# A change to a kernel

A Trainium2 kernel in raw Bass. Each change is traced through the code before it is run; then its result is given, and at the end why.

## The inputs

From the reference program:

~~~python
D_MODEL = 1024
BATCH = 1
SEQ = 128
DEPTH = 1
DEC_BATCH = 1
DEC_SEQ = 128
PAST_LEN = 128
GRID_W = 64
N_HEADS = 8
HEAD_K = D_MODEL // N_HEADS
HEAD_V = D_MODEL // N_HEADS
HGRN_K = N_HEADS * HEAD_K
HGRN_V = N_HEADS * HEAD_V
CHUNK = 16
CONV_DIM = D_MODEL // 2
CONV_WIDTH = 31
N_EXPERTS = 64
N_GROUPS = 8
TOPK_GROUPS = 4
TOP_K = 8
EXPERT_FF = 256
SHARED_FF = 256
ROUTED_SCALE = 2.5
N_MOD = 6
EPS = 1e-6
IN_COLS = 3 * HGRN_K + 2 * HGRN_V + 2 * CONV_DIM + 2 * D_MODEL
kernel_name = 'hybrid_hgrn2_conformer_moe_prefix_diffusion'
_drawn_inputs = setup_inputs
def setup_inputs(seed: int = 0) -> dict:
    key = jax.random.key(seed)
    ks = jax.random.split(key, 32)
    def nrm(k, shape, scale):
        return jax.random.normal(k, shape, jnp.float32) * scale
    d = D_MODEL
    return {
        'x_prompt': nrm(ks[0], (BATCH, SEQ, d), 1.0),
        'x_sample': nrm(ks[1], (DEC_BATCH, DEC_SEQ, d), 1.0),
        'state_hgrn': nrm(ks[2], (DEC_BATCH, DEPTH, 2, N_HEADS, HEAD_K, HEAD_V), 0.3),
        'c': nrm(ks[3], (DEC_BATCH, d), 1.0),
        'c_ctx': nrm(ks[4], (d,), 1.0),
        'w_ada': nrm(ks[5], (DEPTH, d, N_MOD * d), 0.5 * d ** -0.5),
        'b_ada': nrm(ks[6], (DEPTH, N_MOD * d), 0.02),
        'norm1_g': 1.0 + nrm(ks[7], (DEPTH, d), 0.02),
        'w_in': nrm(ks[8], (DEPTH, d, IN_COLS), d ** -0.5),
        'hgrn_lb_logits': nrm(ks[9], (DEPTH, 2, HGRN_K), 0.5),
        'hgrn_norm_g': 1.0 + nrm(ks[10], (DEPTH, HGRN_V), 0.02),
        'w_proj_hgrn': nrm(ks[11], (DEPTH, HGRN_V, d), HGRN_V ** -0.5),
        'conv_dw_w': nrm(ks[12], (DEPTH, CONV_WIDTH, CONV_DIM), CONV_WIDTH ** -0.5),
        'conv_dw_b': nrm(ks[13], (DEPTH, CONV_DIM), 0.02),
        'conv_norm_g': 1.0 + nrm(ks[14], (DEPTH, CONV_DIM), 0.02),
        'conv_norm_b': nrm(ks[15], (DEPTH, CONV_DIM), 0.02),
        'w_proj_conv': nrm(ks[16], (DEPTH, CONV_DIM, d), CONV_DIM ** -0.5),
        'w_out': nrm(ks[17], (DEPTH, d, d), d ** -0.5),
        'norm2_g': 1.0 + nrm(ks[18], (DEPTH, d), 0.02),
        'w_router': nrm(ks[19], (DEPTH, d, N_EXPERTS), d ** -0.5),
        'router_bias': nrm(ks[20], (DEPTH, N_EXPERTS), 0.01),
        'w_expert_gate_up': nrm(ks[21], (DEPTH, N_EXPERTS, d, 2 * EXPERT_FF), d ** -0.5),
        'w_expert_down': nrm(ks[22], (DEPTH, N_EXPERTS, EXPERT_FF, d), EXPERT_FF ** -0.5),
        'w_shared_gate_up': nrm(ks[23], (DEPTH, d, 2 * SHARED_FF), d ** -0.5),
        'w_shared_down': nrm(ks[24], (DEPTH, SHARED_FF, d), SHARED_FF ** -0.5),
        'final_norm_g': 1.0 + nrm(ks[25], (d,), 0.02),
    }
def setup_inputs(seed=0):
    import zlib
    import numpy as np
    out = dict(_drawn_inputs(seed))
    spreads = {}
    factors = {'state_hgrn': 8.0,
     'norm1_g': 2.875,
     'hgrn_norm_g': 6.231,
     'conv_dw_b': 19.177,
     'conv_norm_g': 29.614,
     'conv_norm_b': 37.912,
     'final_norm_g': 7.965,
     'norm2_g': 4.464,
     'router_bias': 3.184}
    for name, (base, spread) in spreads.items():
        noise = np.random.default_rng([zlib.crc32(name.encode()), seed]).standard_normal(out[name].shape)
        drawn = base * np.exp(spread * noise) if base else spread * noise
        out[name] = jnp.asarray(drawn.astype(out[name].dtype))
    for name, factor in factors.items():
        out[name] = (out[name] * factor).astype(out[name].dtype)
    return out
~~~

## The kernel

This version passes the check below. Parts that the changes do not touch are left out, as marked.

~~~python
from contextlib import ExitStack
import concourse.bass as bass
from concourse import mybir
from concourse.alu_op_type import AluOpType as ALU
ACT = mybir.ActivationFunctionType
F32 = mybir.dt.float32
F32R = mybir.dt.float32r
I32 = mybir.dt.int32
U32 = mybir.dt.uint32
AX = mybir.AxisListType.X
P = 128
D = 1024
KD = D // P
NS = 2
T = NS * P
# ... lines 16 to 20 left out
EPS = 1e-6
CW = 31
CC = 4
# ... lines 24 to 61 left out
PLACES = [-16, -8, 152, 160, 168, 112, 120, 88, 16, 24, 80, 144, 32, 40, 48, 0, 8, 72, 56, 96]
EXTRA_PLACES = 12
FINAL_PLACES = (17, 18, 19)
# ... lines 65 to 77 stand in the diff
X_ALL = X_RANK + NR
R_C, R_BADA, R_G1, R_G2, R_HG, R_LB = 0, 16, 64, 72, 80, 88
R_DWB, R_CNG, R_CNB = 104, 108, 112
R_ALL = 116
# ... lines 82 to 88 left out
        self.eng, self.sem, self.n = eng, sem, 0
# ... lines 90 to 93 left out
    def wait(self, n=None):
# ... lines 95 to 98 left out
def build(nc, A, outs):
    y_prompt, y_sample, new_state = outs
    ctx = ExitStack()
    with ctx:
# ... lines 103 to 128 left out
        x_gained = at("x_gained", 152, [P, KD, T])
# ... lines 130 to 138 left out
        consts = at("consts", 189, [P, C_ALL])
        vec = at("vec", 194.5, [P, P])
        small = at("small", 195, [P, 256])
        ones = at("ones", 196, [P, P])
        dw = at("dw", 196.5, [P, CW, CC])
# ... lines 144 to 187 left out
        bank = [pb(f"bank{i}") for i in range(8)]
# ... lines 189 to 192 left out
        gain1 = sm(16, 16)
# ... lines 194 to 196 left out
        csig = sm(80, 16)
        ssq = sm(96, 2)
# ... lines 199 to 203 left out
        mhalf = sm(136, 16)
# ... lines 205 to 207 left out
        b_col = small[0:NE, 166:168]
        u1_bias = sm(168, 8)
        ssqf_h = sm(186, 4)
        ssqf = sm(156, 2)
# ... lines 212 to 218 stand in the diff
        s_init = sem("init_done")
        own_dve, own_act = sem("own_dve"), sem("own_act")
        lb_done, s_u1_rest = sem("lower_bounds_done"), sem("u1_second_half_loaded")
        ssq_ready, rms_ready = sem("ssq_ready"), sem("rms_ready")
        s_pad, part_ready, part_copied = sem("pad_zeroed"), sem("ada_partial"), sem("ada_partial_copied")
        c_sig, c_silu = sem("c_sig"), sem("c_silu")
        xn_done = sem("xn_done")
        mod_ready, mod_done = sem("mod_ready"), sem("mod_done")
        proj_ready = sem("proj_ready")
        act_evac, dve_evac = sem("act_evac"), sem("dve_evac")
# ... lines 229 to 234 left out
        conv_done, mean_ready, cen_done, csq_done = map(sem, ("conv_done", "mean_ready", "centred", "conv_squared"))
        cvar_ready, cms_done, crms_done, cdiag_done = map(sem, ("cvar_ready", "cms_done", "crms_done", "cdiag_done"))
        cb_ready, cn_done, cs_done, cact_done = map(sem, ("conv_bcast_ready", "conv_normed", "conv_sig", "conv_act"))
# ... lines 238 to 240 left out
        o_hi_done, o_lo_done, m_hi_done, m_lo_done = map(sem, ("o_hi_done", "o_lo_done", "merged_hi_done", "merged_lo_done"))
# ... lines 242 to 246 left out
        b_ready, b_copied = map(sem, ("router_shift_ready", "router_shift_copied"))
        lg_done, inv_rms2_done, diag_inv_done = sem("logits_done"), sem("inverse_rms_done"), sem("inverse_rms_diag_done")
        h_hi_done = sem("h2_hi_done")
        sg_ready, sg_done, su_ready, act_s_done = map(sem, ("shared_gate_ready", "shared_silu_done", "shared_up_ready", "shared_act_done"))
# ... lines 251 to 257 left out
        cnt_ready, nx_done, end_ready, oh_done = map(sem, ("count_ready", "nx_done", "end_ready", "onehot_done"))
# ... lines 259 to 262 left out
        built, ga_ready, ga_evac, gbk_ready, gbk_evac = map(sem, ("built", "gather_a", "gather_a_evac", "gather_b", "gather_b_evac"))
# ... lines 264 to 267 left out
        y_done, x2_done, sqf_done, f_ssq, f_rms, out_done, s_out = map(sem, ("y_done", "x2_done", "x2_squared", "final_ssq", "final_rms", "out_done", "stored"))
# ... lines 269 to 313 left out
        def tile_of(name):
            src = blocks[number[name]][1]
# ... lines 316 to 327 left out
            eng.wait_ge(s_chunk[extra_place(b, part, item)], i * 16 + 16 * (LOADS_BEFORE_EXTRAS + 1 - NIT))
        def gu_tile(place):
            return chunk[place][:, :].rearrange("p (k f) -> p k f", k=4)
# ... lines 331 to 344 stand in the diff
                    n_dve += 1
                    fills.append((name, j, dve_evac, n_dve))
        fill_no = {(name, j): n for n, (name, j, _, _) in enumerate(fills)}
        def fill_bank(name, j=0):
            return bank[fill_no[name, j] % 4]
        def released(eng, name):
            if name in split[:apart]:
                eng.wait_ge(w_lo_done, 4 * split.index(name) + 4)
            elif name[:3] == "ada":
                eng.wait_ge(part_ready, ADA.index(int(name[3:])) + 1)
            elif name == "u1":
                eng.wait_ge(u1_part_ready, 1)
            else:
                last = {"pc": ("pc3", 0)}.get(name, (name, 1))
                eng.wait_ge(proj_ready, fill_no[last] + 1)
        def evacuated(eng, name, j=0):
            eng.wait_ge(fills[fill_no[name, j]][2], fills[fill_no[name, j]][3])
        def filled(eng, name, j=0):
            eng.wait_ge(proj_ready, fill_no[name, j] + 1)
# ... lines 364 to 424 left out
        def _(sp):
            def load_block(name):
# ... lines 427 to 429 left out
                ks = slice(0, 4 if name == "u1" else tile_of(name).shape[1])
                sp.dma_start(tile_of(name)[:, ks, :], dict(blocks)[name][:, ks, :]).then_inc(s_w[place[name]], 16)
            def load_part(number, part, e):
                src = dn_src[e] if part == 2 else gu_src[e][:, 4 * part:4 * part + 4, :]
                dst = (dn_tile if part == 2 else gu_tile)(place_of(number))
                sp.dma_start(dst, src).then_inc(s_chunk[place_of(number)], 16)
# ... lines 436 to 438 left out
            for s, x in enumerate((A["x_prompt"], A["x_sample"])):
                sp.dma_start(x_tok[:, s, :], x[0]).then_inc(s_x, 16)
            for name, _ in blocks[:-2]:
                load_block(name)
# ... lines 443 to 449 stand in the diff
                        load_fixed(number)
            filled(sp, "gb1", 1)
            sp.dma_start(s0[:, :, :], A["state_hgrn"][0, 0].rearrange("a h k v -> k (a h) v")).then_inc(s_s0, 16)
            sp.wait_ge(g2_evac, 1)
            sp.dma_start(A["mod_rows"], mod_cols[:, :]).then_inc(s_g2_kept, 16)
            released(sp, "pc")
            sp.dma_start(w_r[:, :, :], A["w_router"][0].rearrange("(k p) e -> p k e", p=P)).then_inc(s_wr, 16)
            sp.dma_start(consts_x[:, :], A["consts_x"]).then_inc(s_wr, 16)
# ... lines 458 to 462 left out
            for number in range(EARLY_CHUNKS, 3 * FIXED):
                if number == 5:
                    sp.wait_ge(o_ready, 4)
                    sp.wait_ge(s_g2_kept, 16)
                    for s in range(NS):
                        sp.dma_start(shift_row[:, s, :].rearrange("p (k c) -> p k c", k=KD), mod_row(0, s)).then_inc(s_s0, 16)
# ... lines 469 to 492 left out
            def load_ranked(place, part, e):
                if part == 2:
                    src, dst = dn_src[bass.ds(e, 1)].rearrange("a p c d -> (a p) c d"), dn_tile(place)
                else:
                    src, dst = gu_src[bass.ds(e, 1)][:, :, 4 * part:4 * part + 4, :].rearrange("a p k f -> (a p) k f"), gu_tile(place)
                sp.dma_start(dst, src).then_inc(s_chunk[place], 16)
            sp.wait_ge(order_done, 1)
            for step in range(FIXED_STEPS, NSTEPS):
                if step == SHARED_STEP:
                    for half in range(2):
                        number = CHUNK_NO["shared gate and up", half]
                        freed(number - NCHUNK)
                        sp.dma_start(gu_tile(place_of(number)), cols(A["w_shared_gate_up"][0], 0)[:, 4 * half:4 * half + 4, :]).then_inc(s_chunk[place_of(number)], 16)
                if step == SHARED_DOWN:
                    number = CHUNK_NO["shared down"]
                    freed(number - NCHUNK)
                    sp.dma_start(dn_tile(place_of(number)), A["w_shared_down"][0].rearrange("(c p) d -> p c d", p=P)).then_inc(s_chunk[place_of(number)], 16)
                experts = []
                for part in range(3):
                    for item in range(ITEMS_OF[step]):
# ... lines 513 to 526 left out
                        for c, loaded_half in enumerate((s_chunk[place_of(number)], s_last_half)):
                            src = dn_src[bass.ds(experts[item], 1)][:, :, c:c + 1, :].rearrange("a p c d -> (a p) c d")
# ... lines 529 to 533 left out
            sp.dma_start(x1_back[:, :, :].rearrange("p k t -> p (k t)"), A["x1"]).then_inc(s_x1_back, 16)
            sp.dma_start(fin_g[:, :], A["final_norm_g"].rearrange("(a d) -> a d", a=1).broadcast_to([P, D])).then_inc(s_x, 16)
# ... lines 536 to 557 left out
        def _(pool):
# ... lines 559 to 562 left out
            nc.gpsimd.memset(mhalf, -0.5).then_inc(s_init, 1)
            nc.gpsimd.memset(ones[:, :], 1.0).then_inc(s_init, 1)
            nc.gpsimd.memset(upad[:, :, :, :], 0.0).then_inc(s_init, 1)
            pool.wait_ge(s_init, 3)
            pool.wait_ge(ssq_ready, 1)
            rsqrt(rms, ssq, 2).then_inc(rms_ready, 1)
            for half in range(2):
                pool.wait_ge(fk_done, 16 + 17 * half)
                c = slice(half * 4 * T, (half * 4 + 4) * T)
                nc.gpsimd.tensor_tensor(k_sum[:, c], qk[:, 2, c], qk[:, 3, c], ALU.add).then_inc(fk_done, 1)
# ... lines 573 to 577 left out
            for j in (1, 2):
# ... lines 579 to 582 left out
                nc.gpsimd.tensor_tensor(sq_sum[:, :], first, tmp[:, j % 2, :], ALU.add).then_inc(sq_summed, 1)
# ... lines 584 to 587 left out
                rsqrt(rmsf[:, s:s + 1], ssqf[:, s:s + 1], 1).then_inc(f_rms, 1)
        @block.scalar
        def _(act):
# ... lines 591 to 620 stand in the diff
            def split_hi(n, quarters):
                loaded(act, split[n])
                for q in quarters:
                    if n not in (0, apart + 1):
                        if split[n - 1][0] == "v" and q < 2:
                            act.wait_ge(w_used, used_by[n - 1] + 1)
                        elif split[n - 1][0] == "v":
                            filled(act, split[n - 1], 1)
                        elif q % 2:
                            filled(act, split[n - 1], q // 2)
                        else:
                            act.wait_ge(w_used, used_by[n - 1] + 1 + q // 2)
                    nc.scalar.activation(part_hi(n, q), tile_of(split[n])[:, :, q * P:(q + 1) * P], ACT.Copy).then_inc(w_hi_done, 1)
            def evacuate_u1(j):
                filled(act, "u1", j)
                for c in range(2):
# ... lines 637 to 650 stand in the diff
            nc.scalar.activation(u1_part[:, :], bank[6][:, :], ACT.Copy).then_inc(u1_part_ready, 1)
            evacuate_u1(1)
            split_hi(0, (2, 3))
            filled(act, "u2", 0)
            split_hi(1, (0, 1))
            act.wait_ge(mod_ready, 3)
            for j in range(2):
                filled(act, "u2", j)
                nc.scalar.activation(tmp[:, j, :], fill_bank("u2", j)[:, :], ACT.Sigmoid).then_inc(act_evac, 1)
# ... lines 660 to 663 left out
            for half in range(2):
                for j in range(2):
                    filled(act, f"q{half}", j)
                    nc.scalar.activation(heads(qk[:, 1, :], half, j), fill_bank(f"q{half}", j)[:, :], ACT.Copy).then_inc(act_evac, 1)
                    split_hi(split.index(f"q{half}") + 1, (2 * j, 2 * j + 1))
                for d, z in enumerate(("zf", "zb")):
                    for j in range(2):
                        filled(act, f"{z}{half}", j)
                        src = fill_bank(f"{z}{half}", j)[:, :]
                        nc.scalar.activation(heads(fg[:, d, :], half, j), src, ACT.Sigmoid)
                        nc.scalar.activation(heads(qk[:, 2 + d, :], half, j), src, ACT.Sigmoid, scale=-1.0).then_inc(act_evac, 1)
# ... lines 675 to 678 left out
                        for hh in range(2):
# ... lines 680 to 682 left out
                            nc.scalar.activation(fg[:, d, c], fg[:, d, c], ACT.Identity, scale=oml[:, i:i + 1], bias=lb[:, i:i + 1]).then_inc(fk_done, 1)
                            nc.scalar.activation(qk[:, 2 + d, c], qk[:, 2 + d, c], ACT.Copy, scale=oml[:, i:i + 1]).then_inc(fk_done, 1)
            def mix_keys(level):
# ... lines 686 to 692 left out
                nc.scalar.activation(dst[:, :, 1, :], halves(qk[:, 3, :], level)[:, :, 1, :], ACT.Copy).then_inc(mix_done, 1)
# ... lines 694 to 696 left out
            for half in range(2):
                for s in range(NS):
                    filled(act, f"v{half}", s)
                    nc.scalar.activation(v_tok[:, s, half * 512:(half + 1) * 512], fill_bank(f"v{half}", s)[:, :], ACT.Copy).then_inc(act_evac, 1)
# ... lines 701 to 705 left out
            act.wait_ge(cen_done, CC)
            nc.scalar.activation(upad_row[:, 0:CC * T], conv[:, :, :].rearrange("p c t -> p (c t)"), ACT.Square).then_inc(csq_done, 1)
# ... lines 708 to 802 left out
            act.dma_start(A["x1"], x_t[:, :, :].rearrange("p k t -> p (k t)")).then_inc(s_x1_kept, 16)
            act.wait_ge(lg_done, 1)
            nc.scalar.activation(score.rearrange("p s e -> p (s e)"), logits, ACT.Sigmoid).then_inc(lg_sig, 1)
            act.wait_ge(inv_rms2_done, 1)
            for s in range(NS):
                nc.scalar.activation(diag_inv[:, s * P:(s + 1) * P], ident, ACT.Copy, scale=inv_rms2[:, s:s + 1]).then_inc(diag_inv_done, 1)
            for j in range(4):
                filled(act, "hr", j)
                s, hf = j // 2, j % 2
                src = fill_bank("hr", j)[:, :].rearrange("t (k p) -> t k p", k=KD)
                ps = slice(64 * hf, 64 * hf + 64)
                nc.scalar.activation(h_hi[:, s, :, ps], src, ACT.Copy, scale=rms2[:, s:s + 1]).then_inc(h_hi_done, 1)
            def gathered(part, n, src=bank[0]):
                act.wait_ge(ga_ready, n)
                nc.scalar.activation(xg[:, 2 * part:2 * part + 2, :].rearrange("p k n -> p (k n)"), src[:, :], ACT.Copy).then_inc(ga_evac, 1)
# ... lines 818 to 820 left out
            def gate(b, n):
# ... lines 822 to 824 left out
                nc.scalar.activation(act_t[:, :, :].rearrange("p c n -> p (c n)"), bank[2 + b][:, 0:2 * P], ACT.Copy).then_inc(t_evac, 1)
# ... lines 826 to 828 left out
            def result_hi(b, n, y_hi=y_hi):
                for h in range(2):
                    act.wait_ge(dn_done, n * 2 + (h + 1))
                    nc.scalar.activation(y_hi[h][:, :], bank[(3 - b, 2 + b)[h]][:, :], ACT.Copy).then_inc(hi_ready, 1)
            for n in range(NSTEPS):
# ... lines 834 to 840 left out
                if n == 0:
                    act.wait_ge(spread2, 1)
                    nc.scalar.activation(inv2[:, :], bank[7][:, 0:T], ACT.Copy).then_inc(inv2_done, 1)
# ... lines 844 to 852 left out
            def final_squares():
                for s in range(NS):
                    for hf in range(2):
# ... lines 856 to 858 left out
                        nc.scalar.activation(fin_sq[:, s, c], fin[:, s, c], ACT.Square, scale=1.0 / 32, accum_out=ssqf_h[:, j:j + 1]).then_inc(sqf_done, 1)
            extras(act, n_extra, lambda: gathered_next(NIT - 1), extra_pair, final_squares)
        @block.vector
# ... lines 862 to 868 stand in the diff
                            vec[:, R_C:R_C + 16].rearrange("p (s k) -> p s k", s=NS), ALU.mult).then_inc(c_silu, 1)
            own.step(V.tensor_tensor(oml, vec[:, R_LB:R_LB + 16], vec[:, R_LB:R_LB + 16], ALU.subtract))
# ... lines 871 to 878 stand in the diff
            def modulation(j0, j1, ready, n):
                dve.wait_ge(mod_ready, ready)
                at_ = ada_sums_at[ready - 1]
                sums = bank[7][:, at_:at_ + 2 * (j1 - j0)].rearrange("p (c i s) -> p s i c", c=4, s=NS)
                for s in range(NS):
                    last = V.tensor_tensor(mod_v[:, j0:j1, s].rearrange("p (i c) -> p i c", c=4), sums[:, s],
                                           vec[:, R_BADA + j0:R_BADA + j1].rearrange("p (i c) -> p i c", c=4), ALU.add)
                    last.then_inc(mod_done, 1)
                dve.wait_ge(mod_done, n)
            def gains(dst, scale, gain):
                g = dst.rearrange("p (k s) -> p k s", s=NS)
                for s in range(NS):
                    own.step(V.scalar_tensor_tensor(g[:, :, s], mod_v[:, scale:scale + 8, s], 1.0, vec[:, gain:gain + 8], ALU.add, ALU.mult))
# ... lines 892 to 895 left out
            for j in (0, 2):
                modulation(8 + 2 * j, 12 + 2 * j, 1 + j // 2, 2 + j)
                for s in range(NS):
# ... lines 899 to 911 stand in the diff
            evacuated(dve, "h3")
            for k in range(KD):
                dve.wait_ge(h1_hi_done, k + 1)
                for s in range(NS):
# ... lines 916 to 922 stand in the diff
                split_lo(1, (2 * j, 2 * j + 1))
                if j == 0:
                    dve.wait_ge(u1_bias_ready, 1)
# ... lines 926 to 928 left out
                for c in range(2):
                    for s in range(NS):
                        uu = upad[:, 2 * j + c, s, PAD:PAD + P]
                        b = 2 * (2 * j + c) + s
# ... lines 933 to 938 stand in the diff
            for w in range(CW):
                if w in before_tap:
                    split_lo(*before_tap[w])
                for c in range(CC):
                    dst = conv[:, c, :].rearrange("p (s t) -> p s t", s=NS)
                    src = upad[:, c, :, w:w + P]
                    tap = dw[:, w, c:c + 1]
                    if w == 0:
                        ins = V.tensor_scalar(dst, src, tap, vec[:, R_DWB + c:R_DWB + c + 1], ALU.mult, ALU.add)
                    else:
                        own.wait(marks[CC * (w - 1) + c])
                        ins = V.scalar_tensor_tensor(dst, src, tap, dst, ALU.mult, ALU.add)
                    if w < CW - 1:
# ... lines 952 to 954 left out
                if w == CW - 4:
                    split_lo(apart, (0, 1))
# ... lines 957 to 963 stand in the diff
                    dve.wait_ge(sc_ready, n + 1)
                    src = bank[4 + n % 2][:, :].rearrange("p (a t) -> p a t", a=4)
                    dst = att[:, 4 * g:4 * g + 4, :]
                    if level < 0:
                        V.copy_predicated(dst, ident.unsqueeze(1).broadcast_to([P, 4, P]).bitcast(U32), src).then_inc(sc_used, 1)
                    else:
                        V.copy_predicated(dst, mask_of[level].bitcast(U32), src).then_inc(sc_used, 1)
# ... lines 971 to 979 left out
            for c in range(CC):
                V.scalar_tensor_tensor(conv[:, c, :], bank[6][:, 0:T], -1.0 / (CC * P), conv[:, c, :], ALU.mult, ALU.add).then_inc(cen_done, 1)
            def og_gate(half):
                for j in range(2):
# ... lines 984 to 989 left out
                    ins.then_inc(dve_evac, 1)
# ... lines 991 to 1098 left out
            for j in range(4):
# ... lines 1100 to 1102 left out
                for kk in range(2):
# ... lines 1104 to 1110 left out
                    for s in range(NS):
                        k = 2 * j + kk
                        dst = x_t[:, k, s * P:(s + 1) * P]
                        src = bank[4][:, s * P:(s + 1) * P] if k == KD - 1 else fill_bank(*key)[:, kk * T + s * P:kk * T + (s + 1) * P]
# ... lines 1115 to 1170 left out
            def h_rest(j):
                dve.wait_ge(h_hi_done, j + 1)
                s, hf = j // 2, j % 2
                src = fill_bank("hr", j)[:, :].rearrange("t (k p) -> t k p", k=KD)
                ps = slice(64 * hf, 64 * hf + 64)
                V.scalar_tensor_tensor(h_lo[:, s, :, ps], src, rms2[:, s:s + 1], h_hi[:, s, :, ps].bitcast(F32), ALU.mult, ALU.subtract).then_inc(dve_evac, 1)
# ... lines 1177 to 1200 left out
            V.tensor_tensor(mask, rep, selm, ALU.not_equal).then_inc(lg_mask, 1)
            filled(dve, "hr", 1)
            h_rest(0)
# ... lines 1204 to 1210 stand in the diff
                h_rest(j)
            def gathered(part, n, src=bank[1]):
                dve.wait_ge(gbk_ready, n)
                V.tensor_copy(xg[:, 2 * part:2 * part + 2, :].rearrange("p k n -> p (k n)"), src[:, :]).then_inc(gbk_evac, 1)
            dve.wait_ge(cnt_ready, 2)
            own.mark(V.scalar_tensor_tensor(key_row[0:NE, :], bank[5][0:NE, 192:192 + NE], 64.0, consts[0:NE, C_KEY:C_KEY + NE], ALU.mult, ALU.add))
            own.step(V.scalar_tensor_tensor(key_col[0:NE, :], bank[5][0:NE, 128:129], 64.0, consts[0:NE, C_KEYCOL:C_KEYCOL + 1], ALU.mult, ALU.add))
            own.step(V.tensor_scalar(above[0:NE, :], key_row[0:NE, :], key_col[0:NE, 0:1], None, ALU.is_gt))
            own.step(V.tensor_reduce(rank_e[0:NE, :], above[0:NE, :], AX, ALU.add))
# ... lines 1220 to 1239 left out
            V.tensor_reduce(nxt[0:NE, 4:5], nxt[0:NE, 0:4], AX, ALU.add).then_inc(nx_done, 1)
# ... lines 1241 to 1250 left out
            def tables():
# ... lines 1252 to 1259 left out
                V.scalar_tensor_tensor(hotb[0:NE, RANKED:NR], hotb[0:NE, RANKED:NR], size[0:NE, 3:4], hot[0:NE, RANKED:NR], ALU.add, ALU.mult).then_inc(oh_done, 1)
# ... lines 1261 to 1343 left out
            def mean_square(s):
                dve.wait_ge(sqf_done, 2 * s + 2)
                V.scalar_tensor_tensor(ssqf[:, s:s + 1], ssqf_h[:, 2 * s:2 * s + 1], EPS, ssqf_h[:, 2 * s + 1:2 * s + 2], ALU.add, ALU.add).then_inc(f_ssq, 1)
            def final_norm(s):
                dve.wait_ge(f_rms, s + 1)
                dve.wait_ge(s_x, 48)
# ... lines 1350 to 1366 left out
        def _(pe):
# ... lines 1368 to 1370 left out
            def open_fill(name, j=0):
                n = fill_no[name, j]
                if n >= 4:
                    pe.wait_ge(fills[n - 4][2], fills[n - 4][3])
                return bank[n % 4]
            pe.wait_ge(s_cst, 16)
# ... lines 1377 to 1383 left out
            def ada_partial(j):
                g = ada_group_of[j]
                first, n = ADA_GROUPS[g]
                arrived(f"ada{ADA[j]}")
                if g >= 2 and j == first:
                    pe.wait_ge(part_copied, g - 1)
                w = tile_of(f"ada{ADA[j]}")
                window = slice(14 - 2 * (j - first), 46 - 2 * (j - first))
                for k in range(KD):
                    q = k % 4
                    ins = mm(bank[4 + g % 2][32 * q:32 * q + 32, :], c_pad[:, k, window], w[:, k, :], start=(j == first and k < 4), stop=(j == first + n - 1 and k >= 4))
                ins.then_inc(part_ready, 1)
            def ada_sums(g):
                pe.wait_ge(part_copied, g + 1)
                n = 2 * ADA_GROUPS[g][1]
                for c in range(4):
                    col = ada_sums_at[g] + c * n
                    ins = mm(bank[7][:, col:col + n], tmp[:, g % 2, c * P:(c + 1) * P], consts[:, C_SUM:C_SUM + n], start=True, stop=True)
                ins.then_inc(mod_ready, 1)
            pe.wait_ge(s_x, 32)
# ... lines 1404 to 1410 stand in the diff
                to_channels((f"h{j}", 0), xn, j).then_inc(proj_ready, 1)
            ada_sums(0)
            for j in range(2, 4):
                to_channels((f"h{j}", 0), xn, j).then_inc(proj_ready, 1)
            def project(name, rhs, kk=KD, parts=range(2), before_k=None, after_k=None):
                arrived(name)
                w = tile_of(name)
                for j in parts:
                    b = open_fill("pc3", 0) if (name, j) == ("pc", 3) else open_fill(name, j)
                    for c in range(2):
                        col = (2 * j + c) * P
                        for k in range(kk):
# ... lines 1423 to 1426 left out
                            ins = mm(b[:, c * T:(c + 1) * T], w[:, k, col:col + P], rhs[:, k, :], start=(k == 0), stop=(k == kk - 1))
                            if k == kk - 1 and c == 1:
                                ins.then_inc(proj_ready, 1)
            def project_parts(name, q):
                n = split.index(name)
                b = open_fill(name, q // 2) if q % 2 == 0 else fill_bank(name, q // 2)
                out = b[:, (q % 2) * T:(q % 2 + 1) * T]
                pe.wait_ge(w_lo_done, 4 * n + q + 1)
                for k in range(KD):
# ... lines 1436 to 1442 stand in the diff
                    ins = mm(out, part_hi(n, q)[:, k, :], h1_lo[:, k, :], start=False, stop=(k == KD - 1))
                ins.then_inc(proj_ready if q % 2 else w_used, 1)
            def project_split(name, x_hi, x_lo, hi_done, lo_done, late=False, after=None):
                n = split.index(name)
                for q in range(4):
                    b = open_fill(name, q // 2) if q % 2 == 0 else fill_bank(name, q // 2)
# ... lines 1449 to 1452 left out
                    for ks in (range(0, 6), range(6, 8)):
                        if late and q == 0:
                            pe.wait_ge(hi_done, 3 + ks[0] // 6)
                            pe.wait_ge(lo_done, 3 + ks[0] // 6)
# ... lines 1457 to 1498 left out
                    ins.then_inc(sc_ready, 1)
            def u1_quarter(q, ks):
# ... lines 1501 to 1507 stand in the diff
                if q % 2 and ks[-1] == KD - 1:
                    ins.then_inc(proj_ready, 1)
            arrived("u1")
            u1_quarter(0, range(0, 4))
            u1_quarter(1, range(0, 4))
            ada_partial(1)
# ... lines 1514 to 1527 stand in the diff
                g = k % 4
                ins = mm(bank[6][32 * g:32 * g + 32, :], shift_pad[:, k, :], tile_of("u1")[:, k, :], start=(k < 4), stop=(k >= 4))
            ins.then_inc(u1_part_ready, 1)
            for name in ("u2", "q0", "zf0", "zb0", "q1", "zf1", "zb1"):
                for q in range(4):
                    project_parts(name, q)
                if name == "u2":
                    pe.wait_ge(u1_part_ready, 2)
                    for c in range(4):
                        ins = mm(bank[6][:, 2 * c:2 * c + 2], u1_part[:, c * P:(c + 1) * P], consts[:, C_SUM:C_SUM + NS], start=True, stop=True)
# ... lines 1538 to 1540 left out
            for level, name in zip(range(-1, LEVELS), ("v0", "v1", "og0", "og1", "ga0", "ga1", "gb0", "gb1")):
# ... lines 1542 to 1555 left out
                if level == -1:
                    pe.wait_ge(conv_done, CC)
                    pe.wait_ge(s_init, 3)
# ... lines 1559 to 1575 left out
            pe.wait_ge(cact_done, CC)
# ... lines 1577 to 1580 left out
            pe.wait_ge(s_s0, 16)
# ... lines 1582 to 1616 left out
            project("pc", conv, kk=CC, parts=(3,))
            for g in range(1, 4):
                heads_to_channels(g)
# ... lines 1620 to 1626 stand in the diff
            project_split("ph1", o_hi, o_lo, o_hi_done, o_lo_done)
            pe.wait_ge(b_copied, 1)
            for s in range(NS):
                ins = mm(bank[6][:, s * NE:(s + 1) * NE], b_col[:, s:s + 1].broadcast_to([NE, P]), consts[0:NE, C_ID:C_ID + NE], start=True, stop=True)
# ... lines 1631 to 1650 left out
            def add_shift(j):
                s, hf = j // 2, j % 2
                pe.wait_ge(diag_inv_done, s + 1)
                mm(by_weight_row(fill_bank("hr", j), 1)[0], diag_inv[:, s * P:(s + 1) * P], shift_row[:, s, hf * 512:(hf + 1) * 512], start=False, stop=True).then_inc(proj_ready, 1)
# ... lines 1655 to 1674 left out
            pe.wait_ge(s_s0, 48)
# ... lines 1676 to 1925 left out
COLUMNS = ["c_ctx", "c", "b_ada", "norm1_g", "norm2_g", "hgrn_norm_g", "hgrn_lb_logits", "conv_dw_b", "conv_norm_g", "conv_norm_b", "conv_dw_w"]
# ... lines 1927 to 1948 left out
def kernel(**inputs):
# ... lines 1950 to 1954 left out
    for name in INPUTS:
        array = np.ascontiguousarray(inputs[name])
        arrays[f"in_{name}"] = array
        aps[name] = nc.dram_tensor(f"in_{name}", array.shape, mybir.dt.from_np(array.dtype), kind="ExternalInput").ap()
    columns = np.concatenate([np.asarray(inputs[name]).reshape(-1, P) for name in COLUMNS])
    arrays["in_columns"] = np.ascontiguousarray(columns.T)
    aps["columns"] = nc.dram_tensor("in_columns", (P, R_ALL + CW * CC), F32, kind="ExternalInput").ap()
    arrays["in_consts"] = constants()
    aps["consts"] = nc.dram_tensor("in_consts", (P, C_ALL), F32, kind="ExternalInput").ap()
    arrays["in_consts_x"] = routing_constants()
    aps["consts_x"] = nc.dram_tensor("in_consts_x", (P, X_ALL), F32, kind="ExternalInput").ap()
    aps["mod_rows"] = nc.dram_tensor("mod_rows_kept", (NS * KD, 2 * P), F32, kind="Internal").ap()
    aps["x1"] = nc.dram_tensor("x1_kept", (P, KD * T), F32, kind="Internal").ap()
# ... lines 1968 to 1972 left out
~~~

## The check

Each version is built for the chip and then run in the instruction-level simulator with its race detector on. The run must end, and the outputs must be finite and agree with the reference within bounds. A version can fail by a data race, a semaphore race, a deadlock, NaN or inf, wrong values, a read of memory that it has not written, or a refusal by the build. The simulator fills memory that was never written with NaN and refuses most reads of bytes that still belong to an earlier tile.

## Change 1, to the kernel above

~~~diff
--- before.py
+++ after.py
@@ -65,13 +65,13 @@
 LOADS_BEFORE_EXTRAS = (len(CHUNK_NO) - EXTRA_PLACES) // NCHUNK + 1
 assert len(RANK_OF) == RANKED and len(CHUNK_NO) == 3 * NE + 3 and len(PLACES) == NCHUNK
 assert len(CHUNK_NO) % NCHUNK >= EXTRA_PLACES
-C_ID, C_MASK = 0, P
+C_ID, C_SUM = 0, P
+C_MASK = C_SUM + 8 * NS
 C_TRI = C_MASK + LEVELS * P
 C_TRIE = C_TRI + P
 C_LT = C_TRIE + NE
 C_ECOL = C_LT + 64
-C_SUM = C_ECOL + 1
-C_KEY = C_SUM + 8 * NS
+C_KEY = C_ECOL + 1
 C_KEYCOL = C_KEY + NE
 C_ALL = C_KEYCOL + 1
 X_IOTA, X_RANK = 0, P + 1
@@ -212,7 +212,7 @@
         rmsf = sm(158, 2)
         nwork = small[0:1, 162:163].bitcast(I32)
         mod_v = mod[:, :, :]
-        s_x, s_cst, s_rows, s_s0, s_wr = map(sem, ("x_and_final_gain_loaded", "identity_loaded", "columns_and_constants_loaded", "s0_then_shift_rows_loaded", "masks_router_and_routing_consts_loaded"))
+        s_x, s_cst, s_rows, s_s0, s_wr = map(sem, ("x_and_final_gain_loaded", "identity_and_sums_loaded", "columns_loaded", "s0_then_shift_rows_loaded", "constants_taps_router_and_routing_consts_loaded"))
         gain1_done, u1_bias_ready, u1_part_ready = map(sem, ("gain1_done", "u1_bias_ready", "u1_bias_rows_made_then_copied"))
         s_w = [sem(f"ring_loaded{i}") for i in range(4)]
         s_chunk = [sem(f"chunk_loaded{i}") for i in range(NCHUNK)]
@@ -331,14 +331,18 @@
         def dn_tile(place):
             return chunk[place][:, :].rearrange("p (c d) -> p c d", c=2)
         fills, n_act, n_dve = [], 0, 0
-        for name, n, by in ([(f"xt{j}", 1, "act") for j in range(4)] + [(f"h{j}", 1, ("dve", "act")[j % 2]) for j in range(4)]
+        even_block_scaled = {}
+        for name, n, by in ([(f"xt{j}", 1, "act") for j in range(4)] + [(f"h{j}", 1, "both") for j in range(4)]
                             + [("u1", 2, "act"), ("u2", 2, "act"), ("q0", 2, "act"), ("zf0", 2, "act"), ("zb0", 2, "act"),
                                ("q1", 2, "act"), ("zf1", 2, "act"), ("zb1", 2, "act"), ("v0", 2, "act"), ("v1", 2, "act"),
                                ("og0", 2, "dve"), ("og1", 2, "dve"), ("ga0", 2, "act"), ("ga1", 2, "act"), ("gb0", 2, "act"),
                                ("gb1", 2, "act"), ("pc", 3, "dve"), ("kt", 4, "act"), ("pc3", 1, "dve"), ("st", 4, "act"), ("ph0", 2, "dve"), ("ph1", 2, "dve"), ("wo0", 2, "dve"), ("wo1", 2, "dve"),
                                ("hr", 4, "dve")]):
             for j in range(n):
-                if by == "act":
+                if by == "both":
+                    n_dve += 1
+                    even_block_scaled[name] = n_dve
+                if by != "dve":
                     n_act += 1
                     fills.append((name, j, act_evac, n_act))
                 else:
@@ -443,7 +447,8 @@
                 if name == "ada3":
                     sp.dma_start(tile_of("u1")[:, 4:KD, :], dict(blocks)["u1"][:, 4:KD, :]).then_inc(s_u1_rest, 16)
                 if name == "ada4":
-                    sp.dma_start(consts[:, C_MASK:C_TRI], A["consts"][:, C_MASK:C_TRI]).then_inc(s_wr, 16)
+                    sp.dma_start(consts[:, C_MASK:C_ALL], A["consts"][:, C_MASK:C_ALL]).then_inc(s_wr, 16)
+                    sp.dma_start(dw[:, :, :].rearrange("p w c -> p (w c)"), A["columns"][:, R_ALL:R_ALL + CW * CC]).then_inc(s_wr, 16)
                     sp.dma_start(b_router[:, :], A["router_bias"].broadcast_to([P, NE])).then_inc(s_wr, 16)
                 if name == "zb1":
                     for number in range(EARLY_CHUNKS):
@@ -591,30 +596,29 @@
             own = Own(act, own_act)
             act.dma_start(consts[:, C_ID:C_MASK], A["consts"][:, C_ID:C_MASK]).then_inc(s_cst, 16)
             act.dma_start(vec[:, 0:R_ALL], A["columns"][:, 0:R_ALL]).then_inc(s_rows, 16)
-            act.dma_start(dw[:, :, :].rearrange("p w c -> p (w c)"), A["columns"][:, R_ALL:R_ALL + CW * CC]).then_inc(s_rows, 16)
-            act.dma_start(consts[:, C_TRI:C_ALL], A["consts"][:, C_TRI:C_ALL]).then_inc(s_rows, 16)
-            act.wait_ge(s_rows, 48)
-            nc.scalar.activation(csig, vec[:, R_C:R_C + 16], ACT.Sigmoid).then_inc(c_sig, 1)
+            act.wait_ge(s_init, 1)
+            nc.scalar.activation(small[:, 184:185], mhalf[:, 0:1], ACT.Sigmoid)
             def copy_partials(g):
                 act.wait_ge(part_ready, sum(ADA_GROUPS[g]))
                 nc.scalar.activation(tmp[:, g % 2, :], bank[4 + g % 2][:, :], ACT.Copy).then_inc(part_copied, 1)
             act.wait_ge(s_x, 32)
             for s in range(NS):
                 own.mark(nc.scalar.activation(xn[:, s, :], x_tok[:, s, :], ACT.Square, accum_out=ssq[:, s:s + 1]))
+            act.wait_ge(s_rows, 16)
+            nc.scalar.activation(csig, vec[:, R_C:R_C + 16], ACT.Sigmoid).then_inc(c_sig, 1)
             for j in range(4):
                 filled(act, f"xt{j}")
                 nc.scalar.activation(x_t[:, 2 * j:2 * j + 2, :].rearrange("p k t -> p (k t)"), fill_bank(f"xt{j}")[:, :],
                                      ACT.Copy).then_inc(act_evac, 1)
             copy_partials(0)
             act.wait_ge(s_init, 3)
-            for j in (1, 3):
-                act.wait_ge(gain1_done, j + 1)
+            for j in range(4):
+                act.wait_ge(gain1_done, 2 + j // 2 * 2)
                 filled(act, f"h{j}")
-                for kk in range(2):
-                    for s in range(NS):
-                        k = 2 * j + kk
-                        src = fill_bank(f"h{j}")[:, kk * T + s * P:kk * T + (s + 1) * P]
-                        ins = nc.scalar.activation(x_gained[:, k, s * P:(s + 1) * P], src, ACT.Copy, scale=gain1[:, 2 * k + s:2 * k + s + 1])
+                k = 2 * j + 1
+                for s in range(NS):
+                    src = fill_bank(f"h{j}")[:, T + s * P:T + (s + 1) * P]
+                    ins = nc.scalar.activation(x_gained[:, k, s * P:(s + 1) * P], src, ACT.Copy, scale=gain1[:, 2 * k + s:2 * k + s + 1])
                 ins.then_inc(act_evac, 1)
                 if j == 1:
                     copy_partials(1)
@@ -637,14 +641,14 @@
                     ins = nc.scalar.activation(upad[:, 2 * j + c, :, PAD:PAD + P],
                                                fill_bank("u1", j)[:, c * T:(c + 1) * T].rearrange("p (s t) -> p s t", s=NS), ACT.Copy)
                 ins.then_inc(act_evac, 1)
+            evacuate_u1(0)
             copy_partials(2)
-            evacuate_u1(0)
             act.wait_ge(mod_done, 6)
             for k in range(KD):
                 for s in range(NS):
                     ins = nc.scalar.activation(h1_hi[:, k, s * P:(s + 1) * P], x_gained[:, k, s * P:(s + 1) * P], ACT.Identity, bias=mod_v[:, M_SH1 + k, s:s + 1])
                 ins.then_inc(h1_hi_done, 1)
-                if k == 3:
+                if k == 1:
                     split_hi(0, (0,))
             split_hi(0, (1,))
             act.wait_ge(u1_part_ready, 1)
@@ -862,7 +866,9 @@
         def _(dve):
             own = Own(dve, own_dve)
             V = nc.vector
-            dve.wait_ge(s_rows, 48)
+            dve.wait_ge(own_act, 2)
+            V.tensor_scalar(ssq, ssq, 1.0 / D, EPS, ALU.mult, ALU.add).then_inc(ssq_ready, 1)
+            dve.wait_ge(s_rows, 16)
             dve.wait_ge(c_sig, 1)
             dve.wait_ge(s_pad, 1)
             V.tensor_tensor(c_pad[:, :, 14:14 + NS].rearrange("p k s -> p s k"), csig.rearrange("p (s k) -> p s k", s=NS),
@@ -871,8 +877,6 @@
             own.step(V.tensor_scalar(oml, oml, 1.0, None, ALU.add))
             own.step(V.tensor_tensor(lb, oml, oml, ALU.subtract))
             V.tensor_scalar(oml, lb, -1.0, 1.0, ALU.mult, ALU.add).then_inc(lb_done, 1)
-            dve.wait_ge(own_act, 2)
-            V.tensor_scalar(ssq, ssq, 1.0 / D, EPS, ALU.mult, ALU.add).then_inc(ssq_ready, 1)
             dve.wait_ge(rms_ready, 1)
             for s in range(NS):
                 V.tensor_scalar(xn[:, s, :], x_tok[:, s, :], rms[:, s:s + 1], None, ALU.mult).then_inc(xn_done, 1)
@@ -899,13 +903,12 @@
                     V.scalar_tensor_tensor(gain1.rearrange("p (k s) -> p k s", s=NS)[:, 2 * j:2 * j + 4, s], mod_v[:, M_SC1 + 2 * j:M_SC1 + 2 * j + 4, s], 1.0,
                                            vec[:, R_G1 + 2 * j:R_G1 + 2 * j + 4], ALU.add, ALU.mult).then_inc(gain1_done, 1)
                 dve.wait_ge(gain1_done, 2 + j)
-                filled(dve, f"h{j}")
-                for kk in range(2):
+                for k in (2 * j, 2 * j + 2):
+                    filled(dve, f"h{k // 2}")
                     for s in range(NS):
-                        k = 2 * j + kk
-                        src = fill_bank(f"h{j}")[:, kk * T + s * P:kk * T + (s + 1) * P]
+                        src = fill_bank(f"h{k // 2}")[:, s * P:(s + 1) * P]
                         ins = V.tensor_scalar(x_gained[:, k, s * P:(s + 1) * P], src, gain1[:, 2 * k + s:2 * k + s + 1], None, ALU.mult)
-                ins.then_inc(dve_evac, 1)
+                    ins.then_inc(dve_evac, 1)
             modulation(0, 8, 3, 6)
             dve.wait_ge(s_pad, 2)
             V.tensor_copy(shift_pad[:, :, 0:NS], mod_v[:, M_SH1:M_SH1 + KD, :]).then_inc(mod_done, 1)
@@ -916,7 +919,7 @@
                     c = slice(s * P, (s + 1) * P)
                     ins = V.scalar_tensor_tensor(h1_lo[:, k, c], x_gained[:, k, c], mod_v[:, M_SH1 + k, s:s + 1], h1_hi[:, k, c].bitcast(F32), ALU.add, ALU.subtract)
                 ins.then_inc(h1_lo_done, 1)
-                if k == 3:
+                if k == 1:
                     split_lo(0, (0,))
             split_lo(0, range(1, 4))
             for j in range(2):
@@ -933,6 +936,7 @@
                         ins = V.scalar_tensor_tensor(uu, uu, u1_bias[:, b:b + 1], sg[:, c, s], ALU.add, ALU.mult)
                 ins.then_inc(u_gated, 1)
             dve.wait_ge(u_gated, 2)
+            dve.wait_ge(s_wr, 48)
             marks = []
             parts = [(n, (2 * j, 2 * j + 1)) for n in range(2, apart) for j in range(2)]
             before_tap = {(5 * n + 1) // 2: part for n, part in enumerate(parts)}
@@ -957,7 +961,7 @@
                 if w == CW - 3:
                     split_lo(apart, (2, 3))
             mask_of = [consts[:, C_MASK + P * lv:C_MASK + P * (lv + 1)].unsqueeze(1).broadcast_to([P, 4, P]) for lv in range(LEVELS)]
-            dve.wait_ge(s_wr, 32)
+            dve.wait_ge(s_wr, 48)
             def score_tiles(level, groups=range(4)):
                 for g in groups:
                     n = 4 * (level + 1) + g
@@ -1204,7 +1208,7 @@
             dve.wait_ge(lg_mask, 1)
             dve.wait_ge(cnt_ready, 1)
             own.step(V.scalar_tensor_tensor(posm, bank[4][:, 0:NS * NE].rearrange("p (s e) -> p s e", s=NS), 1.0, mask, ALU.add, ALU.mult))
-            dve.wait_ge(s_wr, 64)
+            dve.wait_ge(s_wr, 80)
             one_hots(0)
             for j in (1, 2, 3):
                 filled(dve, "hr", j // 2 * 2 + 1)
@@ -1404,7 +1408,6 @@
             for j in range(4):
                 to_channels((f"xt{j}", 0), x_tok, j).then_inc(proj_ready, 1)
             pe.wait_ge(c_silu, 1)
-            pe.wait_ge(s_rows, 48)
             ada_partial(0)
             pe.wait_ge(xn_done, 2)
             for j in range(2):
@@ -1436,7 +1439,6 @@
                     if (n, q) == (0, 0):
                         pe.wait_ge(h1_hi_done, k + 1)
                     mm(out, part_hi(n, q)[:, k, :], h1_hi[:, k, :], start=(k == 0), stop=False)
-                for k in range(KD):
                     mm(out, part_lo(n, q)[:, k, :], h1_hi[:, k, :], start=False, stop=False)
                 pe.wait_ge(h1_lo_done, KD)
                 for k in range(KD):
@@ -1501,7 +1503,9 @@
                 b = open_fill("u1", q // 2) if (q % 2, ks[0]) == (0, 0) else fill_bank("u1", q // 2)
                 w = tile_of("u1")
                 for k in ks:
-                    if q == 0:
+                    if q == 0 and k % 2 == 0:
+                        pe.wait_ge(dve_evac, even_block_scaled[f"h{k // 2}"])
+                    elif q == 0:
                         evacuated(pe, f"h{k // 2}")
                     ins = mm(b[:, (q % 2) * T:(q % 2 + 1) * T], w[:, k, q * P:(q + 1) * P], x_gained[:, k, :],
                              start=(q % 2 == 0 and k == 0), stop=(q % 2 == 1 and k == KD - 1))
@@ -1514,14 +1518,14 @@
             u1_quarter(2, range(0, 4))
             ada_sums(1)
             u1_quarter(3, range(0, 4))
-            ada_partial(2)
             pe.wait_ge(s_u1_rest, 16)
             u1_quarter(0, range(4, 8))
-            u1_quarter(1, range(4, 6))
+            ada_partial(2)
+            u1_quarter(1, range(4, 8))
+            u1_quarter(2, range(4, 6))
             ada_partial(3)
-            u1_quarter(1, range(6, 8))
+            u1_quarter(2, range(6, 8))
             ada_sums(2)
-            u1_quarter(2, range(4, 8))
             u1_quarter(3, range(4, 8))
             pe.wait_ge(mod_done, 7)
             for k in range(KD):
@@ -1620,7 +1624,7 @@
             for j in range(4):
                 final_states(j)
             project_split("ph0", o_hi, o_lo, o_hi_done, o_lo_done, late=True)
-            pe.wait_ge(s_wr, 64)
+            pe.wait_ge(s_wr, 80)
             for k in range(KD):
                 ins = mm(bank[6][0:NE, 0:NS], w_r[:, k, :], mod_v[:, M_SH2 + k, :], start=(k == 0), stop=(k == KD - 1))
             ins.then_inc(b_ready, 1)
~~~

### Trace

1. Hunks in order.
- `C_SUM` moves from behind `C_ECOL` to columns 128..143, and `C_MASK` becomes 144. `C_ALL` keeps its value.
- Semaphore labels of `s_cst`, `s_rows` and `s_wr` change.
- `fills`: `h0..h3` become "both", each with an act_evac and a dve_evac number.
- SP at `ada4`: one load of `consts[C_MASK:C_ALL]`, a load of `dw`, then `b_router`. That is 48 on `s_wr`.
- ACT: `s_rows` carries only `vec`, a Sigmoid writes `small[:,184:185]`, and csig comes after the squares. The `h` loop scales the odd k of every bank. `evacuate_u1(0)` precedes `copy_partials(2)`, and the first split comes at k==1.
- DVE: ssq work first, `h` loop over even k, split at k==1, a new `s_wr` 48 before the taps, and later totals 48 and 80.
- PE: `s_rows` wait removed, hi/lo loops merged, two-sided wait in `u1_quarter`, u1/ada order changed, `s_wr` 80.

2. Constants. Does PE read `C_SUM` before it lands? `act.dma_start(consts[:, C_ID:C_MASK]...)` now covers 0..143, and PE waits `s_cst, 16` first. `ada_sums` takes n = 2 × group size, at most 16 columns. The body of `constants()` and the definition of `ident` are left out, so whether they follow the names cannot be settled here.

3. `s_rows`. `vec` is the only increment, so 16 means complete. csig waits on it, and DVE waits 16 and `c_sig`. PE's removed wait covered `C_SUM` (now `s_cst`) and otherwise only columns or constants read later. The printed lines show no early PE read of these.

4. Warm-up Sigmoid. `act.wait_ge(s_init, 1)`: the printed s_init increments are three from Pool, mhalf first. `mhalf[:,0:1]` is written by then. Column 184 lies between u1_bias (168..175) and ssqf_h (186..189). Owners of 176..185 are not printed.

5. DVE start. `dve.wait_ge(own_act, 2)` needs ACT's two squares, which need `s_x` 32 and the warm-up only. Pool then gets ssq_ready. DVE next waits c_sig, which ACT issues right after the squares. No cycle.

6. Numbers in `fills`. xt0..3 hold act 1..4; h0..3 hold act 5..8 and dve 1..4. Fill numbers 4..7 sit in banks 0..3. u1 is fills 8 and 9, u2 is 10 and 11. Does `open_fill("u1", 0)` overwrite bank 0 under DVE's read? It waits act_evac 5 only, but q=0, k=0 then waits dve_evac 1 before the matmul. Bank 1 opens at q=2, after k=2 of q=0 has waited dve_evac 2. Banks 2 and 3 open at u2, after k=4 and k=6 waited 3 and 4. Overwrite hazard closed.

7. Gains. ACT j=0 and 1 wait gain1_done 2, j=2 and 3 wait 4. DVE's two increments at j=0 cover k 0..3, the next two k 4..7. Odd k 1, 3, 5, 7 are all covered. DVE k list is (0, 2), then (4, 6), reading `h0, h1`, then `h2, h3`. x_gained is complete and written in disjoint blocks.

8. Who orders h1_hi against the even blocks? `evacuate_u1(0)` waits for u1's first fill, whose q=0 loop waited dve_evac 1..4. DVE's h1_lo waits h1_hi_done and `evacuated(dve, "h3")`. Closed.

9. Can ACT and DVE be in the same PSUM bank at once? For h0, both engines wait `filled(..., "h0")` and gain1_done 2. ACT then runs `src = fill_bank(f"h{j}")[:, T + s * P:T + (s + 1) * P]` and DVE runs `src = fill_bank(f"h{k // 2}")[:, s * P:(s + 1) * P]`. The fill is bank 0 on all 128 partitions, columns 256..511 against 0..255. No wait joins the two: ACT never waits on dve_evac 1 here, nor DVE on act_evac 5. The same holds for h1 (bank 1), h2 (bank 2) and h3 (bank 3). Before the change h0 and h2 were read by DVE alone, h1 and h3 by ACT alone.

10. Is read against read harmless? The Trainium skill's PSUM page says it is not: ScalarE and VectorE reads of one bank × 32-partition quadrant together raise `PSUM_COLLISION`, disjoint columns included, and readers mostly get wrong data. The start is released by one event: gain1_done reaches 2 with h0 already filled, as PE issued h0 and h1 before `ada_sums(0)`. Overlap on bank 0 is therefore very likely. Elsewhere, as in `h_rest`, DVE waits h_hi_done before reading the hr bank that ACT read; no such wait stands here.

11. PE order. q0 0:4, q1 0:4, ada_partial(1), q2 0:4, ada_sums(1), q3 0:4, q0 4:8, ada_partial(2), q1 4:8, q2 4:6, ada_partial(3), q2 6:8, ada_sums(2), q3 4:8. ACT's `evacuate_u1(0)` needs q1 only, and `copy_partials(2)` needs both partials. `ada_sums(2)` then finds part_copied 3. The start flag falls on q even, k=0 only, so bank 0 and bank 1 groups stay intact. No cycle.

12. Merged hi/lo loops. start falls at hi k=0 and every other matmul accumulates; w_lo_done 4n+q+1 is waited before either. At k==1 ACT's split gives w_hi_done, then DVE splits quarter 0; PE waits w_lo_done 1. It runs through.

13. The new `dve.wait_ge(s_wr, 48)` before the taps: can it hang? SP loads these after ada4. A ring slot held by a block in `split[:apart]` is released by w_lo_done; of these blocks DVE has done n = 0 and 1 before the taps, while n ≥ 2 is done inside them. Where ada4 stands in `blocks` is left out, so a hang is possible only if its slot chain reaches block n = 2 or later. Not decided. Later totals: 48 + w_r + consts_x = 80, matching both waits.

14. Weighing. The unordered ACT/DVE access to banks 0..3 in step 9 follows from printed lines and arises first, at h0. The ada4 placement and unseen constant builder are later and only possible. The doubt is whether the detector reports two reads of a bank. The forecast is a PSUM bank conflict between the ACT and DVE reads of the h banks.

Verdict before the run: it fails with a data race (chance of passing: 42 in 100).

### Result

The version failed with a data race.

~~~text
PsumBankConflict: PSUM bank conflict (core 0): DVE READ(bank0) and the earlier Activation READ(bank0) both use PSUM bank 0, partitions 0-31, and nothing orders them: the earlier instruction is Activation instruction #12 and engine DVE is only synchronized with Activation instructions through #11.
Prior Instruction I-2076 : ACT Activation wait:S[proj_ready]>=5 out=[dt.float32@x_gained_74_set+256:[[2048, 128], [1, 128]]] in=[dt.float32@bank0_set+256:[[512, 128], [1, 128]], 0, dt.float32@small_88_set+18:[[256, 128], [1, 1]], 0] func=ActivationFunctionType.Copy 
Current Instruction I-2945 : DVE TensorScalarPtr wait:S[proj_ready]>=5 out=[dt.float32@x_gained_74_set:[[2048, 128], [1, 128]]] in=[dt.float32@bank0_set:[[512, 128], [1, 128]], dt.float32@small_88_set+16:[[256, 128], [1, 1]]] op0=AluOpType.mult reverse0=False op1=AluOpType.bypass reverse1=False apply_transpose=False is_tensor_scalar_addr=False is_scalar_tensor_tensor=False is_tensor_tensor_scan=False negate_second_output=False 
~~~

## Trying a fix

Step 9 found this: DVE I-2945 reads columns 0..127 of bank 0 and ACT instruction #12, I-2076, reads 256..383. Both wait only for proj_ready 5, and DVE knows ACT through #11 alone. Each h bank needs an edge between its two readers, so ACT should await that bank's even-block count.

~~~diff
--- before.py
+++ after.py
@@ -615,4 +615,5 @@
             for j in range(4):
                 act.wait_ge(gain1_done, 2 + j // 2 * 2)
+                act.wait_ge(dve_evac, even_block_scaled[f"h{j}"])
                 filled(act, f"h{j}")
                 k = 2 * j + 1
~~~

The new wait takes dve_evac 1 to 4 for h0 to h3, so ACT's odd block follows DVE's even block in every bank, while DVE moves on to the next bank. No cycle appears: DVE finishes h0 and h1 without copy_partials(1), and that copy needs only these two before DVE reaches h2. No count or space changes. The remaining risks are the left-out place of ada4 before the taps and column 184 of small; they weigh less than the closed fault. Chance of passing: 77 in 100.

The patched version passed the check.

The patched version passed, so the edge from DVE's even block to ACT's odd block closes the conflict in all four h banks; it was not run on a chip. The split stays and overlap within a bank is given up. "Both wait only for proj_ready 5" leaves out `act.wait_ge(gain1_done, 2 + j // 2 * 2)` on ACT and `dve.wait_ge(gain1_done, 2 + j)` on DVE, and "needs only these two" leaves out the copy's `act.wait_ge(part_ready, sum(ADA_GROUPS[g]))`.

## Why change 1 failed

The Trainium skill's PSUM page gives the rule: a ScalarE read together with a VectorE read in one bank × quadrant raises `PSUM_COLLISION`, disjoint columns included, and readers mostly get wrong data. A chip would be harmed when the reads overlap in time (not run). Before the change each `h` bank had one reader, by `("dve", "act")[j % 2]`, so these reads needed no wait between the two engines.

The trace in hindsight. The forecast was right, and steps 9 and 10 decided it. The doubt in step 14, whether the detector reports two reads, is settled by the message: it does. Step 13's possible hang at `dve.wait_ge(s_wr, 48)` and step 2's doubt over `constants()` are closed by the patched version, which keeps those lines and ran to the end with right values in the simulator. Step 4 left the owners of `small` columns 176 to 185 open; the run reported no fault there. Steps 2 and 11 lean on the group sizes in `ADA_GROUPS`, which are left out, and step 3 on PE lines that are not printed.

To carry over. When a change splits the evacuation of one PSUM bank × quadrant between ScalarE and VectorE, look for a wait between the two readers: disjoint columns and a shared wait on the matmul do not order them.
